# A change to a kernel

A Trainium2 kernel in raw Bass. Each change is traced through the code before it is run; then its result is given, and at the end why.

## The inputs

From the reference program:

~~~python
D_MODEL = 2048
BATCH = 1
SEQ = 256
DEPTH = 1
ATTN_HEAD_DIM = 64
D_ATTN = D_MODEL // 2
N_ATTN_HEADS = D_ATTN // ATTN_HEAD_DIM
ROT_DIM = ATTN_HEAD_DIM // 4
ROPE_THETA = 500000.0
DILATED_PATTERNS = ((128, 1), (512, 4), (2048, 16))
ATTN_BLOCK = 128
SSM_HEAD_DIM = 64
D_SSM = D_MODEL // 2
N_SSM_HEADS = D_SSM // SSM_HEAD_DIM
SSM_GROUPS = 4
SSM_STATE = 128
CONV_WIDTH = 4
SSD_CHUNK = 128
D_CONV = D_SSM + 2 * SSM_GROUPS * SSM_STATE
DT_MIN = 1e-3
DT_MAX = 1e-1
D_MIX = D_ATTN + D_SSM
D_IN = 3 * D_ATTN + D_SSM + D_CONV + N_SSM_HEADS
N_MEM = 256
N_CROSS_HEADS = 4
CROSS_HEAD_DIM = 128
D_CROSS = N_CROSS_HEADS * CROSS_HEAD_DIM
D_FF = 4 * D_MODEL
EPS = 1e-6
PLE_DIM = 256
RMS_EPS = 1e-6
N_HEADS = 16
QK_NOPE_DIM = 128
QK_ROPE_DIM = 64
V_HEAD_DIM = 128
QK_HEAD_DIM = QK_NOPE_DIM + QK_ROPE_DIM
Q_LORA_RANK = 768
KV_LORA_RANK = 512
ROPE_THETA_2 = 10000.0
Q_BLOCK = 128
D_RNN = D_MODEL
RNN_BLOCKS = 16
RNN_BLOCK_DIM = D_RNN // RNN_BLOCKS
LRU_C = 8.0
def setup_inputs(seed=0):
    out = dict(first_inputs(seed))
    for name, value in second_inputs(seed + 1).items():
        if name != "x":
            out[name + "_2"] = value
    return out
def setup_inputs(seed=0):
    import zlib
    import numpy as np
    out = dict(_drawn_inputs(seed))
    spreads = {}
    factors = {'g_q': 4.307,
     'g_k': 3.848,
     'g_attn_out': 3.756,
     'conv_b': 3.072,
     'g_ssm_out': 4.007,
     'g_cross': 8.0,
     'g_mem': 8.0,
     'g_cq': 8.0,
     'g_ck': 8.0,
     'g_mlp': 2.855,
     'b_gate_2': 62.296,
     'q_norm_2': 8.0,
     'kv_norm_2': 5.996,
     'conv_b_2': 41.584,
     'b_rg_a_2': 200.0,
     'b_rg_x_2': 64.0,
     'ple_norm_2': 200.0,
     'w_rg_a_2': 64.0,
     'w_rg_x_2': 7.306,
     'lru_lambda_2': 60.336,
     'ffn_norm_2': 8.0,
     'w_peer_q_2': 4.476,
     'peer_subkeys_2': 4.473,
     'peer_u_2': 4.93,
     'peer_v_2': 4.438,
     'p_2': 6.385,
     'w_ple_gate_2': 8.0,
     'w_ple_proj_2': 6.396}
    for name, (base, spread) in spreads.items():
        noise = np.random.default_rng([zlib.crc32(name.encode()), seed]).standard_normal(out[name].shape)
        drawn = base * np.exp(spread * noise) if base else spread * noise
        out[name] = jnp.asarray(drawn.astype(out[name].dtype))
    for name, factor in factors.items():
        out[name] = (out[name] * factor).astype(out[name].dtype)
    return out
~~~

## The kernel

This version passes the check below. Parts that the changes do not touch are left out, as marked.

~~~python
from contextlib import ExitStack
import numpy as np
import concourse.bass as bass
from concourse import mybir
F32 = mybir.dt.float32
U32 = mybir.dt.uint32
I32 = mybir.dt.int32
R32 = mybir.dt.float32r
ALU = mybir.AluOpType
ACT = mybir.ActivationFunctionType
AXX = mybir.AxisListType.X
NEG = -1e30
EPS = 1e-6
T = 256
# ... lines 15 to 35 left out
class Queue:
    def __init__(self, sem, chain):
        self.sem, self.chain, self.n, self.ops, self.seen = sem, chain, 0, [], {}
    def wait(self, toks):
        for t in toks:
# ... lines 41 to 46 left out
            if self.seen.get(key, 0) < v:
                self.seen[key] = v
                self.ops.append((0, sem, v))
# ... lines 50 to 57 left out
    def tok(self):
        return (self.sem, self.n, id(self))
# ... lines 60 to 70 left out
class Slot:
    def __init__(self, ap, sem):
        self.ap, self.sem, self.n, self.free = ap, sem, 0, None
        SLOTS.append(self)
    def fill(self, q, fn, *toks):
        q.wait([self.free, *toks])
        self.n += 16
        q.ops.append((2, fn, self.sem))
# ... lines 79 to 81 left out
        self.ap, self.free = ap, None
class Ring:
    def __init__(self, items):
        self.items, self.at = items, 0
    def next(self):
        self.at += 1
        return self.items[(self.at - 1) % len(self.items)]
def step(g):
    if g is not None:
        try:
            next(g)
        except StopIteration:
            pass
def drain(g):
    for _ in g:
        pass
def pipeline(gens):
    live = []
    gens = list(gens)
    while gens or live:
        if gens:
            live.append(gens.pop(0))
        for g in list(live):
            try:
                next(g)
            except StopIteration:
                live.remove(g)
        yield
def twice(g):
    for _ in g:
        step(g)
        yield
def build(nc, A, out):
    ctx = ExitStack()
    with ctx:
# ... lines 117 to 122 left out
        X = sb("X", [128, 16, T])
# ... lines 124 to 126 left out
        with nc.sbuf_tensor("BIG", [128, 20480], F32) as BIG:
# ... lines 128 to 134 left out
        TMP = sb("TMP", [128, 2, 1024])
        RS = sb("RS", [128, 2, T])
        SM = sb("SM", [128, 512])
        GT = sb("GT", [128, T])
        KEEP = sb("KEEP", [128, 4, T])
        RX, CX = KEEP[:, 2, :], KEEP[:, 3, :]
        PS = [ctx.enter_context(nc.psum_tensor(f"ps{i}", [128, 512], F32)) for i in range(8)]
        def con(name):
            o, n = co[name]
            return CON[:, o:o + n]
        def vec(name, i=0, n=1):
            o = vo[name][0] + i
            return VEC[:, o:o + n]
        PE = Queue(sem("s_pe"), False)
        V = Queue(sem("s_v"), True)
        S = Queue(sem("s_a"), True)
# ... lines 151 to 155 left out
        norm_bank = Bank(PS[3][:, :])
        score_banks = Ring([Bank(PS[4][:, :]), Bank(PS[5][:, :])])
        tr_bank = Bank(PS[6][:, :])
        out_bank = Bank(PS[7][:, :])
        tmp_free = [None, None]
        tmp_at = [0]
        rs_free = [None, None]
        rs_at = [0]
        def big(o, n):
            return BIG[:, o:o + n]
        def chunks(o, n):
            return BIG[:, o:o + n * T].rearrange("p (c t) -> p c t", t=T)
        def mm(o, l, r, start, stop, *toks, inc=False):
            return PE(lambda e: e.matmul(o, l, r, start=start, stop=stop, skip_group_check=True), *toks, inc=inc)
# ... lines 170 to 172 left out
        def act(o, i, f, *toks, bias=0.0, scale=1.0, acc=None):
            if acc is not None:
                return S(lambda e: e.activation(o, i, f, bias=bias, scale=scale, accum_out=acc), *toks)
            return S(lambda e: e.activation(o, i, f, bias=bias, scale=scale), *toks)
# ... lines 177 to 182 left out
        def tt(o, a, b, op, *toks):
            return V(lambda e: e.tensor_tensor(o, a, b, op), *toks)
# ... lines 185 to 190 left out
        def load(dst, src, name, q=None):
            s = Slot(dst, sem(name))
# ... lines 193 to 195 left out
        XQ = [Slot(X[:, 4 * i:4 * i + 4, :], sem(f"s_x{i}")) for i in range(4)]
# ... lines 197 to 203 left out
        def split(src, hi, lo, toks, war=None):
# ... lines 205 to 248 left out
        def dense(n, K, cw, a, evac, bg=None, parts=1):
            c = 0
            for _ in range(n):
                if parts > 1:
                    assert cw == 128
                b = None
                for u in range(parts):
                    p, t = take(K * cw)
                    for j in range(cw // 128):
                        if u == 0:
                            b = dense_banks.next()
                        x, k0 = (a[u], 0) if isinstance(a, list) else (a, u * K)
                        for k in range(K):
                            last = products(b.ap[:, 0:T], p, k * cw + j * 128, x, k0 + k, u == 0 and k == 0,
                                            u == parts - 1 and k == K - 1, t, b.free, end=(k == K - 1))
                        p.free = last
                        if u == parts - 1:
                            b.free = evac(c, b.ap[:, 0:T], last)
                            c += 1
                    step(bg)
            return last
        def dense_tok(n, K, cw, a, evac, bg=None, parts=1):
            for c in range(n):
                bs = [dense_banks.next() for _ in range(2)]
                for u in range(parts):
                    p, t = take(K * cw)
                    for i, b in enumerate(bs):
                        o = b.ap[:, 0:cw]
                        for k in range(K):
# ... lines 278 to 282 left out
                            last = mm(o, xl, wh, False, end, inc=(k == K - 1))
# ... lines 284 to 288 left out
        class Squares:
            def __init__(self, nch):
                self.nch, self.n, self.todo = nch, 0, []
            def add(self, src, m, *toks):
                i = tmp_at[0] % 2
                tmp_at[0] += 1
                sq = TMP[:, i, 0:m * T].rearrange("p (c t) -> p c t", t=T)
                a = act(sq, src, ACT.Square, *toks, tmp_free[i])
                self.todo.append((i, sq, m, a))
            def flush(self):
                for i, sq, m, a in self.todo:
                    for k in range(m):
                        self.last = mm(norm_bank.ap[:, 0:T], con("ones"), sq[:, k, :], self.n == 0,
                                       self.n == self.nch - 1, a, norm_bank.free, inc=(k == m - 1))
                        self.n += 1
                    tmp_free[i] = self.last
                self.todo = []
        def tmp():
# ... lines 307 to 314 stand in the diff
            sq = Squares(nch)
            for c0 in range(0, nch, 4):
                m = min(4, nch - c0)
                sq.add(src[:, c0:c0 + m, :], m, toks if len(toks) < nch else toks[c0:c0 + m])
                yield
                sq.flush()
            return sq
        def rms_steps(src, nch, dst, gain, n, toks, war=None, sq=None, keep=None, d0=0, scale=None):
            R = scale
            if R is None:
                if sq is None:
                    sq = yield from sums(src, nch, toks)
                sq.flush()
# ... lines 328 to 334 stand in the diff
                if keep is None:
                    i, buf = tmp()
                else:
                    i, buf = None, keep[:, c0:c0 + m, :]
                for c in range(m):
                    t = stt(buf[:, c, :], src[:, c0 + c, :], gain(c0 + c), R, ALU.mult, ALU.mult, toks,
                            war if i is None else tmp_free[i])
                if scale is None:
                    rs_free[r] = t
                t = dst.cut(buf[:, 0:m, :], d0 + c0, m, t, war)
                if i is not None:
                    tmp_free[i] = t
                c0 += m
                yield
        def rms(*args, **kw):
            drain(rms_steps(*args, **kw))
            return V.tok()
        def head_rstd(src, nch, per, n, toks, dst):
# ... lines 353 to 358 stand in the diff
                sq = TMP[:, i, :].rearrange("p (c t) -> p c t", t=T)
# ... lines 360 to 382 stand in the diff
                                        self.a.hi[:, c, :].bitcast(F32), ALU.mult, ALU.subtract, hi, self.war)
# ... lines 384 to 391 stand in the diff
            return tt(o, ps, RX, ALU.mult, *toks)
        def columns(row, c0):
            for i in range(2):
                p = tr(tr_bank.ap[:, i * 128:i * 128 + 128], row[:, i * 128:i * 128 + 128], V.tok(), tr_bank.free,
                       inc=(i == 1))
            tr_bank.free = vcopy(SM[:, c0:c0 + 2], tr_bank.ap[:, 0:256:128], p)
            return tr_bank.free
        def residual(c, ps, tok):
            xt[c] = tt(X[:, c, :], X[:, c, :], ps, ALU.add, tok)
            xn[0].add(c, xt[c])
            return xt[c]
        def residual_only(c, ps, tok):
# ... lines 404 to 410 stand in the diff
                v = stt(P.ap, b.ap, scale, mask, ALU.mult, ALU.add, t, P.free)
                b.free = v
                V(lambda e: e.tensor_reduce(den[:, 0:2], P.ap.rearrange("p (a k) -> p a k", a=2), AXX, ALU.max,
                                            negate=True))
                m = V.tok()
                for i in range(2):
                    a = act(P.ap[:, i * T:i * T + T], P.ap[:, i * T:i * T + T], ACT.Exp, m,
                            bias=den[:, i:i + 1], acc=den[:, 2 + i:3 + i])
            else:
                V(lambda e: e.tensor_reduce(den[:, 0:2], b.ap.rearrange("p (a k) -> p a k", a=2), AXX, ALU.max,
                                            negate=True), t)
                m = ts(den[:, 0:2], den[:, 0:2], scale, None, ALU.mult, None)
                for i in range(2):
                    a = act(P.ap[:, i * T:i * T + T], b.ap[:, i * T:i * T + T], ACT.Exp, m, P.free,
                            bias=den[:, i:i + 1], scale=scale, acc=den[:, 2 + i:3 + i])
                b.free = a
            recip(den[:, 4:6], den[:, 2:4], a)
# ... lines 428 to 435 stand in the diff
                       v, tr_bank.free, inc=(n == len(blocks) - 1))
            P.free = t
            w = 128 * len(blocks)
            a = scopy(PT.ap[:, 0:w], tr_bank.ap[:, 0:w], t, PT.free)
            tr_bank.free = a
            yield
            lo, hi = o.base_partition() if callable(o.base_partition) else o.base_partition, o.shape[0]
            ob = out_bank.ap[lo:lo + hi, 0:T]
            mm(ob, vl(0), PT.ap[:, 0:T], True, False, a, out_bank.free, otok)
            if causal:
                t = mm(out_bank.ap[lo:lo + hi, 128:T], vl(1), PT.ap[:, T:T + 128], False, True, inc=True)
            else:
                t = mm(ob, vl(1), PT.ap[:, T:2 * T], False, True, inc=True)
            PT.free = t
            out_bank.free = scopy(o, ob, t)
            yield
        class Buf:
            def __init__(self, ap):
                self.ap, self.free = ap, None
# ... lines 455 to 464 left out
        VT = big(4096, 2048).rearrange("p (i d) -> p i d", i=2)
        Z = chunks(6144, 8)
        XBC = chunks(8192, 16)
# ... lines 468 to 500 left out
        dense(16, 8, 128, h1, evac_qk, g_an, parts=2)
        drain(g_an)
        qkr = [None] * 16
        def norm_rope():
# ... lines 505 to 507 left out
            for c in range(16):
                b = score_banks.next()
                for j in range(2):
                    t = mm(b.ap[64 * j:64 * j + 64, 0:T], con("ident")[0:32, 2 * c + j:2 * c + j + 1].to_broadcast([32, 64]),
                           rb, True, True, t_r, b.free, inc=(j == 1))
                t = stt(QK[:, c, :], QK[:, c, :], vec("g_q" if c < 8 else "g_k"), b.ap[:, 0:T], ALU.mult, ALU.mult, t)
# ... lines 514 to 516 left out
                yield
                b = score_banks.next()
                p = mm(b.ap[:, 0:T], con("rot1"), QK[:, c, :], True, True, t, b.free, inc=True)
                rt = TMP[:, 1, 0:T]
                t = tt(rt, b.ap[:, 0:T], CS1[:, 1, :], ALU.mult, p, t_cs[0], tmp_free[1])
                b.free = t
                tt(QK[:, c, :], QK[:, c, :], CS1[:, 0, :], ALU.mult, p)
                qkr[c] = tt(QK[:, c, :], QK[:, c, :], rt, ALU.add)
                tmp_free[1] = qkr[c]
# ... lines 526 to 532 stand in the diff
            yield
        def before():
            yield from norm_rope()
            yield from mem_sums()
        g_nr = before()
        t_v = [None]
        def evac_v(i, c0, n, ps, tok):
# ... lines 540 to 546 stand in the diff
            c, lo = h // 2, 64 * (h % 2)
            q, k = QK[lo:lo + 64, c, :], QK[lo:lo + 64, 8 + c, :]
            def score(b, free):
                for i in range(2):
                    t = mm(b[:, i * T:i * T + T], q[:, i * 128:i * 128 + 128], k, True, True,
# ... lines 552 to 559 stand in the diff
        def evac_dt(c, ps, tok):
            t = tt(DT, ps[0:16, :], RX[0:16, :], ALU.mult, tok)
            t_dt[0] = ts(DT, DT, vec("dt_bias")[0:16, :], None, ALU.add, None)
            return t
        dense(1, 8, 128, h1, evac_dt, g_nr, parts=2)
        t_zs = [None] * 8
        t_xbc = [None] * 16
        CK = chunks(2048, 4)
        CV = big(3072, 1024).rearrange("p (i d) -> p i d", i=2)
        def log1p_exp(x, m, y, z, p, tok):
            ts(m, x, 0.0, None, ALU.max, None, tok)
            ts(y, x, -1.0, None, ALU.mult, None)
            t = tt(y, x, y, ALU.min)
            t = act(y, y, ACT.Exp, t)
            ts(z, y, 2.0, None, ALU.add, None, t)
            recip(z, z)
            tt(y, y, z, ALU.mult)
            tt(z, y, y, ALU.mult)
            ts(p, z, 1.0 / 17, None, ALU.mult, None)
            for d in (15, 13, 11, 9, 7, 5, 3):
                stt(p, p, 1.0 / d, z, ALU.add, ALU.mult)
            stt(p, p, 1.0, y, ALU.add, ALU.mult)
            return stt(x, p, 2.0, m, ALU.mult, ALU.add)
        DA = SM[0:16, 0:T]
        ACS = KEEP[0:16, 1, :]
        ACT_ = SM[:, 320:352].rearrange("p (i h) -> p i h", i=2)
        DTT = SM[:, 352:384].rearrange("p (i h) -> p i h", i=2)
        SSB = 14848
# ... lines 588 to 594 stand in the diff
        def ssd_pre():
            xx = [TMP[0:16, i, j * T:j * T + T] for i in range(2) for j in range(2)]
            V.wait([tmp_free[0], tmp_free[1]])
            t = log1p_exp(DT, *xx, t_dt[0])
            tmp_free[0] = tmp_free[1] = t
            yield
            yield
            al = SM[0:16, 288:289]
            a = act(al, vec("a_log")[0:16, :], ACT.Exp, t)
            ts(DA, DT, al, -1.0, ALU.mult, ALU.mult, a)
            for i in range(2):
                V(lambda e, i=i: e.tensor_tensor_scan(ACS[:, i * 128:i * 128 + 128], con("ones")[0:16, :],
                                                      DA[:, i * 128:i * 128 + 128], 0.0, ALU.mult, ALU.add))
# ... lines 608 to 610 left out
            for src, dst in ((ACS, ACT_), (DT, DTT)):
                for i in range(2):
                    p = tr(tr_bank.ap[:, i * 16:i * 16 + 16], src[:, i * 128:i * 128 + 128], t, tr_bank.free,
                           inc=(i == 1))
# ... lines 615 to 626 left out
        def ssd_x(c0):
            while t_xbc[c0] is None or t_xbc[15] is None:
                yield
            yield
            for i in range(2):
                for c in range(c0, c0 + 4):
                    p = tr(tr_bank.ap[:, (c - c0) * 128:(c - c0) * 128 + 128], XBC[:, c, i * 128:i * 128 + 128],
                           t_xbc[c], tr_bank.free, inc=(c == c0 + 3))
                tr_bank.free = t_xst[0] = vcopy(XST[:, i, c0 * 128:c0 * 128 + 512], tr_bank.ap[:, :], p)
                yield
        t_acs, t_bt, t_xst = [None], [None], [None]
        cbt = [None]
        def ssd_head(h):
            g, c, lo = h // 4, h // 2, 64 * (h % 2)
            Bg, Cg = XBC[:, 8 + g, :], XBC[:, 12 + g, :]
            if h % 4 == 0:
                sb_ = score_banks.next()
                for i in range(2):
                    p = mm(sb_.ap[:, i * 128:i * 128 + 128], Bg[:, i * 128:i * 128 + 128],
# ... lines 646 to 652 stand in the diff
            E_ = EE[k]
# ... lines 654 to 668 stand in the diff
            a = scopy(PV.ap, tr_bank.ap[:, 0:64], p, PV.free)
            tr_bank.free = a
            yield
            ob = out_bank.ap[lo:lo + 64, 0:T]
# ... lines 673 to 680 stand in the diff
            sst[c] = tt(Z[lo:lo + 64, c, :], Z[lo:lo + 64, c, :], y, ALU.mult, t_zs[c])
            yield
        def head_norm(src, toks, g):
            rb = SM[0:4, 0:T]
            t_r = head_rstd(src, 4, 1, 128, toks, rb)
            yield
            for c in range(4):
                b = score_banks.next()
                t = mm(b.ap[:, 0:T], con("ident")[0:4, c:c + 1].to_broadcast([4, 128]), rb, True, True, t_r, b.free,
                       inc=True)
                b.free = stt(src[:, c, :], src[:, c, :], vec(g), b.ap[:, 0:T], ALU.mult, ALU.mult, t)
                yield
        t_attn, t_memcut, ckt = [None], [None], [None] * 4
        mxa = Act(bigr(4096, 8), bigr(0, 8))
        mxs = Act(bigr(16384, 8), bigr(18432, 8))
        def mixers():
            yield from g_nr
            yield from ssd_pre()
            APT[0].free = [tmp_free[0], tmp_free[1]]
            yield from pipeline(attn(h) for h in range(16))
            tmp_free[1] = [tmp_free[1], APT[0].free]
            t_attn[0] = [PE.tok(), S.tok()]
# ... lines 703 to 721 stand in the diff
                                 [sst[2 * g + 1]], t_memcut, d0=2 * g)
        g_bg = mixers()
        def evac_z(c, ps, tok):
            t = scaled(Z[:, c, :], ps, tok)
            if c % 4 == 3:
                z = act(Z[:, c - 3:c + 1, :], Z[:, c - 3:c + 1, :], ACT.Silu, t)
                for j in range(c - 3, c + 1):
                    t_zs[j] = z
            return t
        dense(8, 8, 128, h1, evac_z, g_bg, parts=2)
        ctok = [None] * 16
        def conv(dst, ps, w, b, tok):
            t_ps = scaled(CX, ps, tok)
            t = ts(dst, CX, w(3), b, ALU.mult, ALU.add)
# ... lines 736 to 748 left out
        late = []
        for c in range(17):
            if c < 16:
                late.append(act(mh.hi[:, c, :], MEM[:, c, :], ACT.Identity, t_mem, t_hfree, scale=vec("g_mem", c)))
            if c:
                mh.tok[c - 1] = stt(mh.lo[:, c - 1, :], MEM[:, c - 1, :], vec("g_mem", c - 1),
                                    mh.hi[:, c - 1, :].bitcast(F32), ALU.mult, ALU.subtract, late[c - 1], t_hfree)
        t_memcut[0] = V.tok()
        assert t_attn[0] is not None
        def evac_ck(c, ps, tok):
            ckt[c] = tt(CK[:, c, :], ps, KEEP[:, 0, :], ALU.mult, tok, t_attn[0])
            return ckt[c]
        dense(4, 8, 128, mh, evac_ck, twice(g_bg), parts=2)
        t_cv = [None]
        def evac_cv(i, c0, n, ps, tok):
            t_cv[0] = act(CV[:, i, c0:c0 + n], ps, ACT.Identity, tok, t_rm[0], scale=SM[:, 291 + i:292 + i])
            return t_cv[0]
# ... lines 766 to 772 stand in the diff
        def evac_cq(c, ps, tok):
            cqt[0] = scaled(CQ[:, c, :], ps, tok)
            return cqt[0]
        t_hfree = dense(4, 8, 128, hc, evac_cq, parts=2)
        drain(head_norm(CQ, [cqt[0]], "g_cq"))
        t_cqn = V.tok()
        CP = [Buf(big(4096 + 512 * i, 512)) for i in range(3)]
        CPT = Buf(big(5632, 512))
        cot = [None] * 4
        def cross(h):
            def score(b, free):
                for i in range(2):
                    t = mm(b[:, i * T:i * T + T], CQ[:, h, i * 128:i * 128 + 128], CK[:, h, :], True, True,
                           t_cqn, t_ckn[0], free, inc=(i == 1))
                return t
            den = SM[:, 256 + 8 * (h % 4):264 + 8 * (h % 4)]
# ... lines 789 to 791 left out
        drain(pipeline(cross(h) for h in range(4)))
# ... lines 793 to 814 left out
        CKV, KR, C_Q = chunks(8192, 4), chunks(9216, 1), chunks(9472, 6)
# ... lines 816 to 821 left out
        MASK = Slot(con("mask"), sem("s_mask"))
# ... lines 823 to 829 left out
        c2t = {}
        LOW = BIG[:, 8192:8192 + 11 * T].rearrange("p (c t) -> p c t", t=T)
        def evac_low(c, ps, tok):
            c2t[c] = scaled(LOW[:, c, :], ps, tok, t_bfree)
            return c2t[c]
        dense(11, 8, 128, hn, evac_low, parts=2)
        xrt = [None] * 16
        ytk = [None] * 16
        def evac_xr(c, ps, tok):
            V.wait([t_bfree])
            t_ps, xrt[c] = conv(XR[:, c, :], ps, lambda j: vec("conv_w2", 4 * c + j), vec("conv_b2", c), tok)
            return t_ps
        RA = BIG[:, 17664:18688].rearrange("p (c t) -> p c t", t=T)
        RI = BIG[:, 18688:19712].rearrange("p (c t) -> p c t", t=T)
        RM = TMP[:, 0, :].rearrange("p (c t) -> p c t", t=T)
        def rglru():
            t_prev = None
# ... lines 847 to 852 stand in the diff
                    mm(bk.ap[:, 0:T], WRG[:, c * 128:c * 128 + 128], XR[:, c, :], True, True, t_rg, xrt[c], bk.free)
                    p = mm(bk.ap[:, T:2 * T], WRG[:, 2048 + c * 128:2048 + c * 128 + 128], XR[:, c, :], True, True,
                           inc=True)
                    a = act(RA[:, j, :], bk.ap[:, 0:T], ACT.Sigmoid, p, t_prev, bias=vec("b_a", c))
                    a = act(RI[:, j, :], bk.ap[:, T:2 * T], ACT.Sigmoid, p, bias=vec("b_x", c))
                    bk.free = a
                    t = ts(RA[:, j, :], RA[:, j, :], NSP[:, c:c + 1], None, ALU.mult, None, a)
                    yield
                t = tt(RI, RI, XR[:, c0:c0 + 4, :], ALU.mult)
                a = act(RM, RA, ACT.Tanh, t, tmp_free[0], scale=-1.0)
                a = act(RA, RA, ACT.Exp, t)
                yield
                sq = TMP[:, 1, :].rearrange("p (c t) -> p c t", t=T)
# ... lines 866 to 878 left out
        dense(16, 8, 128, hn, evac_xr, g_rg, parts=2)
# ... lines 880 to 890 left out
        dense(16, 8, 128, hn, evac_yr, g_rg, parts=2)
# ... lines 892 to 899 left out
        dense(16, 8, 128, hn, evac_gate(GR, 16), parts=2)
        t_hfree = dense(16, 8, 128, hn, evac_gate(GA_, 0), parts=2)
        ys = hs_act()
        for c in range(0, 16, 4):
            ys.cut(YR[:, c:c + 4, :], c, 4, ym[c], t_hfree)
        t_yfree = V.tok()
        def rope2(buf, tok):
            bk = score_banks.next()
            p = mm(bk.ap[:, 0:T], con("rot2"), buf, True, True, tok, bk.free, inc=True)
            rt = TMP[:, 1, 0:T]
            t = tt(rt, bk.ap[:, 0:T], CS1[:, 1, :], ALU.mult, p, tmp_free[1], t_trig)
            bk.free = t
            tt(buf, buf, CS1[:, 0, :], ALU.mult, p)
# ... lines 913 to 928 stand in the diff
        V2 = [HF[:, 1, 2048:4096], big(4096, 2048)]
        qt2 = {}
        qpt = [None] * 8
        def evac_uq(c, ps, tok):
            if c < 16:
                qt2[c] = scopy(QN[:, c, :], ps, tok, xo[0])
                return qt2[c]
            qt2[c] = scopy(QP[:, c - 16, :], ps, tok, t_yo)
            return qt2[c]
        t_uq = dense(24, 6, 128, cqs, evac_uq)
# ... lines 939 to 946 left out
        def evac_v2(i, c0, n, ps, tok):
            v2t[0] = scopy(V2[i][:, c0:c0 + n], ps, tok, t_yo, t_uq)
            return v2t[0]
        dense_tok(8, 4, 256, cks, evac_v2)
        MP = [Buf(big(6144, 512)), Buf(big(6656, 512)), Buf(big(7168, 512))]
        t_ckfree = PE.tok()
        MPT = Buf(TMP[:, 0, 0:384])
        mot = [None] * 16
        def mla(h):
            lo = 64 * (h % 2)
            def score(b, free):
                for i in range(2):
# ... lines 959 to 965 stand in the diff
                V.wait([t_mask])
            if h == 0:
                MPT.free = tmp_free[0]
            den = SM[:, 256 + 8 * (h % 4):264 + 8 * (h % 4)]
            yield from softmax_head(MP[h % 3], MPT, den, score, 192.0 ** -0.5, con("mask"), True,
                                    lambda kt: V2[kt][:, h * 128:h * 128 + 128], QN[:, h, :], v2t[0])
            mot[h] = S.tok()
        g_ml = pipeline(mla(h) for h in range(16))
        drain(g_ml)
        tmp_free[0] = MPT.free
# ... lines 976 to 986 left out
        dense(16, 8, 128, os_, evac_ao, parts=2)
        xn[0] = Normed("ffn_norm", PE.tok())
        dense(16, 8, 128, mix, residual, parts=2)
# ... lines 990 to 1006 left out
        gs = Ring([Slot(big(12288 + 2048 * i, 2048), sem(f"s_r{i}")) for i in range(4)])
        def scoring():
# ... lines 1009 to 1022 left out
            for g in range(4):
                while pqt[4 * g + 3] is None:
                    yield
                for i in range(2):
                    bk = score_banks.next()
# ... lines 1028 to 1053 left out
        def route(i, h):
            while sct[i][h // 2] is None:
                yield
            V.wait([sct[i][h // 2], tmp_free[0]])
# ... lines 1058 to 1090 left out
        late = [False]
        def values(i, h, t):
            g, d, den = part(i, h)
            stt(g, g, den[:, 1:2], d, ALU.mult, ALU.mult, t)
            for k in range(16 * h, 16 * h + 16):
                s, t = gather(A["peer_v"], i, k)
                if k == 0:
                    t = ts(ACC[:, i, :], s.ap, GA[:, i, 0:1], None, ALU.mult, None, t, t_hfree)
                else:
                    t = stt(ACC[:, i, :], s.ap, GA[:, i, k:k + 1], ACC[:, i, :], ALU.mult, ALU.add, t)
                s.free = acct[i] = t
                yield
        def part(i, h):
            n = 384 + 2 * (8 * i + h)
            return GA[:, i, 16 * h:16 * h + 16], DOT[:, i, 16 * h:16 * h + 16], SM[:, n:n + 2]
        def experts():
            work = [(i, h) for h in range(8) for i in range(2)]
            routes, ready = chain(work), []
            for i, h in work:
                while ext[i][h] is None:
                    if sct[i][h // 2] is None:
                        yield
                    else:
                        step(routes)
                g, d, den = part(i, h)
# ... lines 1116 to 1127 stand in the diff
            for head in ready:
                yield from values(*head)
        def chain(work):
            for i, h in work:
                yield from route(i, h)
        g_sc, g_ex = scoring(), experts()
        def beside():
            while True:
                step(g_sc)
                step(g_ex)
                yield
        t_hfree = dense(16, 8, 128, hp, evac_pq, beside(), parts=2)
        drain(g_sc)
        t_pqfree = [PE.tok(), S.tok()]
        late[0] = True
# ... lines 1143 to 1152 left out
        for n, _ in enumerate(g_ex):
# ... lines 1154 to 1156 left out
        for c0 in range(0, 16, 2):
            bk = score_banks.next()
# ... lines 1159 to 1174 left out
        sq = Squares(16)
        dense(16, 8, 128, hg, evac_pg, parts=2)
# ... lines 1177 to 1191 left out
        def _(e):
            SP.play(e)
        @block.gpsimd
        def _(e):
            G.play(e)
        @block.scalar
        def _(e):
            S.play(e)
        @block.vector
        def _(e):
            V.play(e)
        @block.tensor
        def _(e):
# ... lines 1205 to 1243 left out
def kernel(**inp):
# ... lines 1245 to 1302 left out
    vec = {
# ... lines 1304 to 1325 left out
~~~

## The check

Each version is built for the chip and then run in the instruction-level simulator with its race detector on. The run must end, and the outputs must be finite and agree with the reference within bounds. A version can fail by a data race, a semaphore race, a deadlock, NaN or inf, wrong values, a read of memory that it has not written, or a refusal by the build. The simulator fills memory that was never written with NaN and refuses most reads of bytes that still belong to an earlier tile.

## Change 1, to the kernel above

~~~diff
--- before.py
+++ after.py
@@ -307,8 +307,8 @@
             i = tmp_at[0] % 2
             tmp_at[0] += 1
             return i, TMP[:, i, :].rearrange("p (c t) -> p c t", t=T)
-        def rstd(sq, dst, n, *war):
-            a = act(dst, norm_bank.ap[:, 0:T], ACT.Sqrt, sq.last, *war, bias=con("eps"), scale=1.0 / n)
+        def rstd(last, dst, n, *war):
+            a = act(dst, norm_bank.ap[:, 0:T], ACT.Sqrt, last, *war, bias=con("eps"), scale=1.0 / n)
             norm_bank.free = a
             recip(dst, dst, a)
         def sums(src, nch, toks):
@@ -328,7 +328,7 @@
                 r = rs_at[0] % 2
                 rs_at[0] += 1
                 R = RS[:, r, :]
-                rstd(sq, R, n, rs_free[r])
+                rstd(sq.last, R, n, rs_free[r])
             c0 = 0
             while c0 < nch:
                 m = min(1 if c0 == 0 else 3 if c0 == 1 else 4, nch - c0)
@@ -353,6 +353,7 @@
             rows = nch * per
             name, w = ("sel2", 30) if per == 2 else ("sel1", 3)
             sel = con(name)
+            bk = score_banks.next()
             for c0 in range(0, nch, 4):
                 i = tmp_at[0] % 2
                 tmp_at[0] += 1
@@ -360,23 +361,34 @@
                 a = act(sq, src[:, c0:c0 + 4, :], ACT.Square, toks, tmp_free[i])
                 for k in range(4):
                     c = c0 + k
-                    p = mm(norm_bank.ap[0:rows, 0:T], sel[:, w - per * c:w - per * c + rows], sq[:, k, :],
-                           c == 0, c == nch - 1, a, norm_bank.free, inc=(k == 3))
+                    p = mm(bk.ap[0:rows, 0:T], sel[:, w - per * c:w - per * c + rows], sq[:, k, :],
+                           c == 0, c == nch - 1, a, bk.free, inc=(k == 3))
                 tmp_free[i] = p
-            a = act(dst, norm_bank.ap[0:rows, 0:T], ACT.Sqrt, p, bias=con("eps")[0:rows, :], scale=1.0 / n)
-            norm_bank.free = a
+            a = act(dst, bk.ap[0:rows, 0:T], ACT.Sqrt, p, bias=con("eps")[0:rows, :], scale=1.0 / n)
+            bk.free = a
             return recip(dst, dst, a)
         class Normed:
             def __init__(self, gain, war, a=None):
                 self.a, self.gain, self.war = a or hs_act(), gain, war
-                self.sq, self.late = Squares(16), []
+                self.late, self.n, self.todo, self.free = [], 0, [], [list(tmp_free)] * 8
             def add(self, c, tok, m=1):
                 for j in range(c, c + m):
                     hi = act(self.a.hi[:, j, :], X[:, j, :], ACT.Identity, tok, self.war, scale=vec(self.gain, j))
                     self.low()
                     self.late.append((j, hi))
-                self.sq.flush()
-                self.sq.add(X[:, c:c + m, :], m, tok)
+                while len(self.todo) > 2 or sum(q[2] for q in self.todo) + m > 8:
+                    self.flush()
+                s = c % 8
+                sq = TMP[:, s // 4, s % 4 * T:(s % 4 + m) * T].rearrange("p (c t) -> p c t", t=T)
+                self.todo.append((s, sq, m, act(sq, X[:, c:c + m, :], ACT.Square, tok, self.free[s:s + m])))
+            def flush(self):
+                s, sq, m, a = self.todo.pop(0)
+                for k in range(m):
+                    self.n += 1
+                    self.last = mm(norm_bank.ap[:, 0:T], con("ones"), sq[:, k, :], self.n == 1, self.n == 16, a,
+                                   norm_bank.free, inc=(k == m - 1))
+                for k in range(s, s + m):
+                    self.free[k] = self.last
             def low(self):
                 for c, hi in self.late:
                     self.a.tok[c] = stt(self.a.lo[:, c, :], X[:, c, :], vec(self.gain, c),
@@ -384,8 +396,10 @@
                 self.late = []
             def done(self):
                 self.low()
-                self.sq.flush()
-                rstd(self.sq, RX, 2048, V.tok())
+                while self.todo:
+                    self.flush()
+                tmp_free[0] = tmp_free[1] = self.last
+                rstd(self.last, RX, 2048, V.tok())
                 return self.a
         xn = [None]
         def scaled(o, ps, *toks):
@@ -404,7 +418,7 @@
             xt[c] = tt(X[:, c, :], X[:, c, :], ps, ALU.add, tok)
             return xt[c]
         xt = [t_x[c // 4] for c in range(16)]
-        def softmax_head(P, PT, den, score, scale, mask, causal, vl, o, otok):
+        def softmax_head(P, PT, den, score, scale, mask, causal, vl, o, otok, ahead=2):
             b = score_banks.next()
             t = score(b.ap, b.free)
             if mask is not None:
@@ -428,8 +442,8 @@
             for i in range(2):
                 n = 128 if causal and i == 0 else T
                 v = ts(P.ap[:, i * T:i * T + n], P.ap[:, i * T:i * T + n], den[:, 4 + i:5 + i], None, ALU.mult, None)
-            yield
-            yield
+            for _ in range(ahead):
+                yield
             blocks = [(0, 0), (1, 0), (1, 1)] if causal else [(0, 0), (1, 0), (0, 1), (1, 1)]
             for n, (i, k) in enumerate(blocks):
                 t = tr(tr_bank.ap[:, n * 128:n * 128 + 128], P.ap[:, i * T + k * 128:i * T + k * 128 + 128],
@@ -526,7 +540,7 @@
                 yield
         def mem_sums():
             sq = yield from sums(MEM, 16, [t_mem])
-            rstd(sq, KEEP[:, 0, :], 2048)
+            rstd(sq.last, KEEP[:, 0, :], 2048)
             yield
             yield
             t_rm[0] = columns(KEEP[:, 0, :], 291)
@@ -540,7 +554,7 @@
             t_v[0] = act(VT[:, i, c0:c0 + n], ps, ACT.Identity, tok, t_rv[0], scale=SM[:, 289 + i:290 + i])
             return t_v[0]
         dense_tok(4, 4, 256, h1, evac_v, twice(g_nr), parts=4)
-        AP_ = [Buf(big(14848 + 512 * i, 512)) for i in range(3)]
+        AP_ = [Buf(big(o, 512)) for o in (12288, 14848, 15360, 15872)]
         APT = [Buf(TMP[:, 1, 512:896])]
         atok = [None] * 8
         def attn(h):
@@ -552,8 +566,8 @@
                            qkr[c], qkr[8 + c], free, inc=(i == 1))
                 return t
             den = SM[:, 256 + 8 * (h % 4):264 + 8 * (h % 4)]
-            yield from softmax_head(AP_[h % 3], APT[0], den, score, 1.0, con("mask"), True,
-                                    lambda kt: VT[:, kt, h * 64:h * 64 + 64], q, t_v[0])
+            yield from softmax_head(AP_[h % 4], APT[0], den, score, 1.0, con("mask"), True,
+                                    lambda kt: VT[:, kt, h * 64:h * 64 + 64], q, t_v[0], 3)
             atok[c] = S.tok()
         DT = GT[0:16, :]
         t_dt = [None]
@@ -588,7 +602,7 @@
         CB = big(SSB, 256).rearrange("p (i l) -> p i l", i=2)
         EE = [big(SSB + 256 + 256 * i, 256) for i in range(2)]
         WW = [Buf(big(SSB + 768 + 256 * i, 256)) for i in range(2)]
-        ECS = [Buf(big(SSB + 1280 + 128 * i, 128)) for i in range(2)]
+        ECS = [Buf(big(SSB + 1280, 128)), Buf(big(SSB + 1408, 128)), Buf(SM[:, 0:128])]
         XW = Buf(SM[:, 384:448])
         PV = Buf(SM[:, 448:512])
         sst = [None] * 8
@@ -646,7 +660,7 @@
                            Cg[:, i * 128:i * 128 + 128], True, True, sb_.free, t_xbc[8 + g], t_xbc[12 + g], inc=(i == 1))
                 sb_.free = cbt[0] = tt(CB, sb_.ap[:, 0:T].rearrange("p (i l) -> p i l", i=2),
                                        con("triu").unsqueeze(1).to_broadcast([128, 2, 128]), ALU.mult, p)
-            k = h % 2
+            k, ecs = h % 2, ECS[h % 3]
             sb_ = score_banks.next()
             p = mm(sb_.ap[:, 0:T], con("ident")[0:16, h:h + 1].to_broadcast([16, 128]), ACS, True, True,
                    sb_.free, t_acs[0], inc=True)
@@ -654,15 +668,16 @@
             for i in range(2):
                 t = ts(E_[:, i * 128:i * 128 + 128], sb_.ap[:, i * 128:i * 128 + 128], ACT_[:, i, h:h + 1], 0.0,
                        ALU.subtract, ALU.min, p)
-            a = act(ECS[k].ap, sb_.ap[:, 128:T], ACT.Exp, t, ECS[k].free)
+            a = act(ecs.ap, sb_.ap[:, 128:T], ACT.Exp, t, ecs.free)
             sb_.free = a
             a = act(E_, E_, ACT.Exp, t)
+            yield
             t_xw = ts(XW.ap, XST[:, 0, h * 64:h * 64 + 64], E_[:, 127:128], DTT[:, 0, h:h + 1], ALU.mult, ALU.mult, a,
                       XW.free, t_xst[0])
             for i in range(2):
                 t = stt(WW[k].ap[:, i * 128:i * 128 + 128], E_[:, i * 128:i * 128 + 128], DTT[:, i, h:h + 1],
                         CB[:, i, :], ALU.mult, ALU.mult, WW[k].free)
-            t = tt(ECS[k].ap, ECS[k].ap, Cg[:, 128:T], ALU.mult, t_xbc[12 + g])
+            t = tt(ecs.ap, ecs.ap, Cg[:, 128:T], ALU.mult, t_xbc[12 + g])
             yield
             p = mm(tr_bank.ap[:, 0:64], BT[:, g * 128:g * 128 + 128], XW.ap, True, True, t_xw, t_bt[0], tr_bank.free, inc=True)
             XW.free = p
@@ -673,8 +688,8 @@
             xs = XST[:, :, h * 64:h * 64 + 64]
             mm(ob[:, 0:128], xs[:, 0, :], WW[k].ap[:, 0:128], True, True, t, t_xst[0], out_bank.free)
             mm(ob[:, 128:T], xs[:, 1, :], WW[k].ap[:, 128:T], True, False)
-            p = mm(ob[:, 128:T], PV.ap, ECS[k].ap, False, True, a, inc=True)
-            WW[k].free = ECS[k].free = PV.free = p
+            p = mm(ob[:, 128:T], PV.ap, ecs.ap, False, True, a, inc=True)
+            WW[k].free = ecs.free = PV.free = p
             y = XBC[lo:lo + 64, c, :]
             t = stt(y, y, vec("d_skip", c)[lo:lo + 64, :], ob, ALU.mult, ALU.add, p)
             out_bank.free = t
@@ -703,19 +718,13 @@
             yield from rms_steps(QT, 8, mxa, lambda c: vec("g_attn", c), 1024, t_attn, t_attn)
             yield from ssd_b()
             yield from ssd_x(0)
-            for g in range(4):
-                if g == 2:
-                    yield from ssd_x(4)
-                yield from pipeline(ssd_head(h) for h in range(4 * g, 4 * g + 4))
-                while t_memcut[0] is None:
-                    yield
-                if g:
-                    yield from ssm_norm(g - 1)
+            yield from pipeline(ssd_head(h) for h in range(8))
+            yield from ssd_x(4)
+            while t_memcut[0] is None:
+                yield
+            yield from pipeline([ssm_norm(0), *(ssd_head(h) for h in range(8, 12)), ssm_norm(1),
+                                 *(ssd_head(h) for h in range(12, 16)), ssm_norm(2)])
             yield from ssm_norm(3)
-            while ckt[3] is None:
-                yield
-            yield from head_norm(CK, ckt, "g_ck")
-            t_ckn[0] = V.tok()
         t_ckn = [None]
         def ssm_norm(g):
             yield from rms_steps(Z[:, 2 * g:2 * g + 2, :], 2, mxs, lambda c: vec("g_ssm", 2 * g + c), 256,
@@ -766,7 +775,10 @@
         t_hfree = dense_tok(2, 4, 256, mh, evac_cv, twice(g_bg), parts=4)
         drain(g_bg)
         xn[0] = Normed("g_cross", t_hfree)
-        t_mx = dense(16, 8, 128, [mxa, mxs], residual, parts=2)
+        g_ck = head_norm(CK, ckt, "g_ck")
+        t_mx = dense(16, 8, 128, [mxa, mxs], residual, g_ck, parts=2)
+        drain(g_ck)
+        t_ckn[0] = V.tok()
         hc = xn[0].done()
         CQ = chunks(0, 4)
         cqt = [None]
@@ -847,6 +859,7 @@
             for c0 in range(0, 16, 4):
                 while xrt[c0 + 3] is None:
                     yield
+                yield
                 for j in range(4):
                     c = c0 + j
                     bk = score_banks.next()
@@ -913,16 +926,20 @@
             t = tt(buf, buf, rt, ALU.add)
             tmp_free[1] = t
             return t
-        t_kr = rope2(KR[:, 0, :], c2t[10])
         cqs = Act(bigr(4096, 6), bigr(4096 + 6 * T, 6))
-        rms(C_Q, 6, cqs, lambda c: vec("q_norm", c), 768, [c2t[10]], t_yfree)
         cks = Act(bigr(4096 + 12 * T, 4), bigr(9472, 4))
-        rms(CKV, 4, cks, lambda c: vec("kv_norm", c), 512, [c2t[10]], V.tok())
+        t_kr = [None]
+        def low_norms():
+            yield from rms_steps(C_Q, 6, cqs, lambda c: vec("q_norm", c), 768, [c2t[10]], t_yfree)
+            yield from rms_steps(CKV, 4, cks, lambda c: vec("kv_norm", c), 512, [c2t[10]], V.tok())
+            t_kr[0] = rope2(KR[:, 0, :], c2t[10])
         xo = [None]
         def evac_yo(c, ps, tok):
             xo[0] = tt(XR[:, c, :], GR[:, c, :], ps, ALU.mult, tok, gtok[16 + c])
             return xo[0]
-        t_yo = dense(16, 8, 128, ys, evac_yo, parts=2)
+        g_low = low_norms()
+        t_yo = dense(16, 8, 128, ys, evac_yo, g_low, parts=2)
+        drain(g_low)
         QN = GR
         QP = HF[:, 0, 0:2048].rearrange("p (c t) -> p c t", t=T)
         K2 = HF[:, :, :].rearrange("p a b -> p (a b)")[:, 2048:6144].rearrange("p (c t) -> p c t", t=T)
@@ -959,7 +976,7 @@
                     mm(b[:, i * T:i * T + T], QN[:, h, i * 128:i * 128 + 128], K2[:, h, :], True, False,
                        qt2[h], k2t[h], free, v2t[0])
                     t = mm(b[:, i * T:i * T + T], QP[lo:lo + 64, h // 2, i * 128:i * 128 + 128],
-                           KR[lo:lo + 64, 0, :], False, True, qpt[h // 2], t_kr, inc=(i == 1))
+                           KR[lo:lo + 64, 0, :], False, True, qpt[h // 2], t_kr[0], inc=(i == 1))
                 return t
             if h < 3:
                 MP[h].free = t_ckfree
@@ -1116,12 +1133,14 @@
                 a = act(g, g, ACT.Exp, ext[i][h], acc=den[:, 0:1])
                 for k in range(16):
                     dot(i, 16 * h + k)
-                    step(routes)
+                    if not late[0] or k % 4:
+                        step(routes)
                     yield
                 t = act(d, d, ACT.Gelu_apprx_tanh, V.tok())
                 while late[0] and ready:
-                    for _ in values(*ready.pop(0)):
-                        step(routes)
+                    for n, _ in enumerate(values(*ready.pop(0))):
+                        if n % 2:
+                            step(routes)
                         yield
                 recip(den[:, 1:2], den[:, 0:1], a)
                 ready.append((i, h, t))
~~~

### Trace

1. The hunks in order.
- `rstd` takes a token; its three callers follow.
- `head_rstd` accumulates in `score_banks.next()` (PS4/PS5) instead of `norm_bank`.
- `Normed` keeps eight square slots in `TMP`, with its own `free` list; `done` sets `tmp_free`.
- `softmax_head` gains `ahead`; `attn` uses 3 with four `AP_` buffers, one new at BIG 12288.
- `ECS` gains `SM[:, 0:128]`, index `h % 3`; `ssd_head` gains a `yield` after the Exp.
- `mixers` pipelines heads 0–7 together, then heads 8–15 mixed with `ssm_norm`.
- `head_norm(CK)` moves under the `g_cross` dense.
- `rglru` gains a `yield`.
- `low_norms` runs under the `evac_yo` dense; `t_kr` becomes a list.
- `experts` steps `routes` less often.

2. `Normed` alone. With m=1, `add(c)` flushes while `len(self.todo) > 2`, so `add(3)` flushes chunk 0 and `add(c)` flushes chunk c−3. `add(8)` takes slot 0 and waits on `free[0]`, the matmul of chunk 0, set at `add(3)`. `add(15)` takes slot 7, freed at `add(10)`. With m=4, `add(8)` finds the sum 8+4 > 8, flushes chunk group 0 and then reuses slots 0–3 behind that token. `n` runs 1 to 16, so start and stop fall once each. The slot reuse is closed by `self.free[s:s + m]`.

3. Does `g_ck` share `TMP` with the live `Normed`? `dense` evacuates chunk c at u=1 and calls `step(bg)` after each part. The first step comes after u=0 of chunk 0, before any `add`. It runs `head_rstd` whole: ScalarE writes `TMP[:, i, :]` (1024 columns), four matmuls read it, and `tmp_free[i] = p`. `Normed.free` was copied by `list(tmp_free)` at construction, so it does not hold `p`. If i=0, the Square of `add(0)` overwrites `TMP[:, 0, 0:256]` that `p` reads. Its wait is `tok = xt[0]`, the residual add, which waits on the last matmul of chunk 0, u=1. That matmul is issued after `p`. The Trainium skill, TensorE: Matmul & The Clock Gate, states that matmuls start and end in program order, so `p` is complete. The chain p → last → xt[0] → Square closes this, and it closes slot 4 likewise for i=1. `head_rstd` now leaves `norm_bank` to `Normed`, and `bk.free = a` guards the score bank.

4. `AP_` at 12288: `XBC = chunks(8192, 16)` ends at 8192 + 4096 = 12288, so the two do not overlap. What else lies at 12288–12800 while `attn` runs is in lines left out. With `ahead` 3 a head has three segments: score in round h, transposes in h+3, output in h+4. `AP_[h % 4]` is next written in round h+4, after `P.free = t` of round h+3. `den` is used only in the first segment.

5. `ssd_head` now has four segments: A (up to the Exp), B (`XW`, `WW`, `ecs`), C (`PV`), D (output). `pipeline` appends one generator per round and steps `live` oldest first. Head h runs A in round h, B in h+1, C in h+2 and D in h+3.
- `ECS[h % 3]`: D(h) precedes A(h+3) in round h+3, so `ecs.free` is current.
- `WW[h % 2]`: D(h) precedes B(h+2) in round h+3; closed by `WW[k].free`.
- `XW`: C(h) precedes B(h+1) in round h+2; closed by `XW.free = p`.
- `PV`: D(h) precedes C(h+1); closed by `PV.free`.
- `EE[h % 2]`: B(h) reads it in round h+1 and A(h+2) rewrites it in h+2, both on the chained V queue.
- `CB`, one buffer: round 4 emits D1, C2, B3, A4, so B3 reads group 0's `CB` before A4 rewrites it on V.
- `ECS[2] = SM[:, 0:128]` overlaps `DA` and `rb`. `DA` was consumed by the V scans, and the Exp waits on a later V token `t`.

6. The third pipeline starts `ssm_norm(0)` in round 0, heads 8–11 in rounds 1–4, `ssm_norm(1)` in 5, heads 12–15 in 6–9 and `ssm_norm(2)` in 10. `ssm_norm(2)` needs `sst[5]`, last set by D(11) in round 7. It is evaluated in round 10, so it is current. Each norm has segments Square, then flush with `rstd` and chunk 0, then chunk 1. They occupy rounds 0–2, 5–7 and 10–12, so `norm_bank` groups never interleave. `ssd_x(4)` is emitted before head 8 reads `XST` columns 512 and up, and `t_xst[0]` is read at emission.

7. Where does `mxs` land? `mxs = Act(bigr(16384, 8), bigr(18432, 8))`, and the SSD scratch ends at 14848 + 1408 + 128 = 16384, so they are disjoint. The cut waits on `war = t_memcut`, which the `while` guarantees is set.

8. `CK` at 2048–3072 is normalised in place during the dense that reads `mxa` at `bigr(4096, 8)` and `bigr(0, 8)`. Eight chunks cover 0–2048, so they do not overlap. `rb = SM[0:4, 0:T]` overlaps `ECS[2]`, whose last users are heads 2, 5, 8, 11 and 14. ScalarE's Sqrt writes `rb` after `p`, a matmul later than D(14)'s read. The Square before it waits on `ckt`, and D(14)'s V work is ordered through PE: its matmul waited on `t`, the V write of `ecs`. That chain orders both accesses. `t_ckn[0]` is set after `drain(g_ck)` and before `cross`.

9. `low_norms`. `cqs` covers 4096–7168, `cks.hi` covers 7168–8192, and `cks.lo` at 9472–10496 overlays `C_Q`. The `V.tok()` argument is evaluated after the first `rms_steps` ends, so it covers the V reads of `C_Q`. The ScalarE Squares of `C_Q` precede them through `rstd`. These writes now run beside the dense that reads `ys` and writes `XR`. The body of `hs_act` and the places of `XR` and `GR` are in lines left out. In the old order the same writes came before that dense while `ys` and `GR` were live, and `cqs` and `cks` were read after it had written `XR`, so they cannot overlap. `rope2` uses `TMP[:, 1, 0:T]` behind `tmp_free[1]`, and `t_kr[0]` is set by `drain(g_low)` before `mla` reads it.

10. `experts`. `step(routes)` is skipped on some trips. The loop `while ext[i][h] is None` still steps `routes` until the head is routed, so emission ends. The bodies of `route` and `dot` are left out. The extra `yield` in `rglru` only delays emission, by one step in each group of four chunks. `assert t_attn[0] is not None` needs one more round of `attn`, and 48 steps of background lie before it; the total demanded depends on lines left out.

11. Weighing. No printed line shows an unordered access or a wrong index. The riskiest new access is the Square in `Normed("g_cross").add` writing `TMP` with a `free` list that misses `head_rstd`'s `p`. It is closed by `tok` from `tt(X[:, c, :], X[:, c, :], ps, ALU.add, tok)` together with matmul program order. The remaining doubt lies in BIG 12288, in other `TMP` users beside later `Normed` instances, and in the routing code, all unprinted. The forecast is a pass.

Verdict before the run: it passes the check (chance of passing: 62 in 100).

### Result

The version passed the check.

## Why change 1 passed

A near version failed with a data race:

~~~text
RaceCondition: Single-core race (core 0)
WRITE(BIG) without proper synchronization with prior op READ(BIG) which is PE instruction #2573, but this WRITE is only synchronized with PE instructions through #2546.
Prior Instruction I-20027 :  PE Matmult wait:S[s_a]>=221 out=[dt.float32@ps7_set+128:[[512, 64], [1, 128]]] in=[dt.float32@BIG_set+16128:[[20480, 128], [1, 128]], dt.float32@SM_set+448:[[512, 128], [1, 64]]] start_tensor_calc=False stop_tensor_calc=True tile_size=(128, 64) tile_position=(0, 0)  update:S[s_pe]++1
[cut]
~~~

From that version to this one:

~~~diff
--- before.py
+++ after.py
@@ -603,5 +603,5 @@
         EE = [big(SSB + 256 + 256 * i, 256) for i in range(2)]
         WW = [Buf(big(SSB + 768 + 256 * i, 256)) for i in range(2)]
-        ECS = [Buf(big(SSB + 1280 + 128 * i, 128)) for i in range(2)]
+        ECS = [Buf(big(SSB + 1280, 128)), Buf(big(SSB + 1408, 128)), Buf(SM[:, 0:128])]
         XW = Buf(SM[:, 384:448])
         PV = Buf(SM[:, 448:512])
@@ -661,5 +661,5 @@
                 sb_.free = cbt[0] = tt(CB, sb_.ap[:, 0:T].rearrange("p (i l) -> p i l", i=2),
                                        con("triu").unsqueeze(1).to_broadcast([128, 2, 128]), ALU.mult, p)
-            k = h % 2
+            k, ecs = h % 2, ECS[h % 3]
             sb_ = score_banks.next()
             p = mm(sb_.ap[:, 0:T], con("ident")[0:16, h:h + 1].to_broadcast([16, 128]), ACS, True, True,
@@ -669,5 +669,5 @@
                 t = ts(E_[:, i * 128:i * 128 + 128], sb_.ap[:, i * 128:i * 128 + 128], ACT_[:, i, h:h + 1], 0.0,
                        ALU.subtract, ALU.min, p)
-            a = act(ECS[k].ap, sb_.ap[:, 128:T], ACT.Exp, t, ECS[k].free)
+            a = act(ecs.ap, sb_.ap[:, 128:T], ACT.Exp, t, ecs.free)
             sb_.free = a
             a = act(E_, E_, ACT.Exp, t)
@@ -678,5 +678,5 @@
                 t = stt(WW[k].ap[:, i * 128:i * 128 + 128], E_[:, i * 128:i * 128 + 128], DTT[:, i, h:h + 1],
                         CB[:, i, :], ALU.mult, ALU.mult, WW[k].free)
-            t = tt(ECS[k].ap, ECS[k].ap, Cg[:, 128:T], ALU.mult, t_xbc[12 + g])
+            t = tt(ecs.ap, ecs.ap, Cg[:, 128:T], ALU.mult, t_xbc[12 + g])
             yield
             p = mm(tr_bank.ap[:, 0:64], BT[:, g * 128:g * 128 + 128], XW.ap, True, True, t_xw, t_bt[0], tr_bank.free, inc=True)
@@ -689,6 +689,6 @@
             mm(ob[:, 0:128], xs[:, 0, :], WW[k].ap[:, 0:128], True, True, t, t_xst[0], out_bank.free)
             mm(ob[:, 128:T], xs[:, 1, :], WW[k].ap[:, 128:T], True, False)
-            p = mm(ob[:, 128:T], PV.ap, ECS[k].ap, False, True, a, inc=True)
-            WW[k].free = ECS[k].free = PV.free = p
+            p = mm(ob[:, 128:T], PV.ap, ecs.ap, False, True, a, inc=True)
+            WW[k].free = ecs.free = PV.free = p
             y = XBC[lo:lo + 64, c, :]
             t = stt(y, y, vec("d_skip", c)[lo:lo + 64, :], ob, ALU.mult, ALU.add, p)
~~~

The easiest place to break is the new `yield` after `a = act(E_, E_, ACT.Exp, t)`, which gives `ssd_head` four segments. `pipeline` starts one head per round and steps the oldest first. Head h writes its `ECS` buffer on ScalarE in round h, and the matmul `p = mm(ob[:, 128:T], PV.ap, ecs.ap, ...)` reads it in round h+3. The deciding rule comes from the code: a `.free` token is read when the instruction is emitted, so it protects only if the last reader was emitted earlier.

With `ECS[h % 3]`, head h+3 writes in round h+3, after head h has set `ecs.free = p`. With two buffers, head h+2 writes in round h+2, and its wait holds the token of head h−2.

The message fits. I-20027 is a matmul into `ps7` reading `BIG_set+16128`, which is 14848 + 1280, `ECS[0]`, and `SM_set+448`, which is `PV.ap`. The write is cut from the message; it is likely the Exp of head h+2, covered only through PE #2546 while the read is #2573. Before the change, three segments put that read in round h+2 ahead of the write, so two buffers sufficed.

The third buffer overlaps `DA` and `rb`; the run reported no race there. A chip was not run.

The trace in hindsight. The forecast was right. Step 5 decided it: it counted four segments and showed D(h) emitted before A(h+3), so `ecs.free` is current. The closing step ranked the `Normed` Square in `TMP` riskiest; the near run failed at `ECS`.

Step 3 is false in one detail: `p`, as stored in `tmp_free[i]`, is the fourth matmul and reads columns 768 to 1024, while columns 0 to 256 are read by the first; program order covers both, so the conclusion stands. Step 10 is not shown false, but it cannot be checked from the printed code in "48 steps of background": the printed denses that step `g_bg` before the assert give 16 (`evac_z`, 8 × 2); the remainder lies in left-out lines.

Steps 4, 9 and 10 rested on left-out lines, and steps 5 and 8 on the unprinted body of `Queue`. The pass settles the assert and the routing loop, and, for the simulator only, BIG 12288 and the other `TMP` users.

To carry over. When a `yield` is added to a generator run by a round-robin pipeline, count for each rotating buffer the rounds from its first write to its last read. Check that the reader which sets `.free` is emitted before the next user's write takes that token.
